# A change to a kernel

A Trainium2 kernel in Tile. Each change is traced through the code before it is run; then its result is given, and at the end why.

## The inputs

From the reference program:

~~~python
D_MODEL = 1024
BATCH = 1
SEQ = 1024
DEPTH = 2
POOL_WINDOWS = (2, 4, 8, 16)
POOL_GROUP = D_MODEL // 8
POOL_WIDTH = POOL_GROUP * len(POOL_WINDOWS)
SSM_D_INNER = D_MODEL
SSM_HEAD_DIM = 64
SSM_HEADS = SSM_D_INNER // SSM_HEAD_DIM
SSM_GROUPS = 2
SSM_STATE = 128
SSM_CONV = 4
SSM_CHUNK = 128
SSM_CONV_DIM = SSM_D_INNER + 2 * SSM_GROUPS * SSM_STATE
EVEN_IN = POOL_WIDTH + SSM_D_INNER + SSM_CONV_DIM + SSM_HEADS
EVEN_MIX = POOL_WIDTH + SSM_D_INNER
FOX_HEADS = 8
FOX_HEAD_DIM = 64
FOX_WIDTH = FOX_HEADS * FOX_HEAD_DIM
MLA_HEADS = 8
MLA_NOPE = 64
MLA_ROPE = 32
MLA_V = 64
MLA_Q_RANK = 512
MLA_KV_RANK = 256
ROPE_THETA = 10000.0
ODD_IN = 3 * FOX_WIDTH + FOX_HEADS + MLA_Q_RANK + MLA_KV_RANK + MLA_ROPE
ODD_MIX = FOX_WIDTH + MLA_HEADS * MLA_V
ATTN_BLOCK = 128
D_FF = -(-8 * D_MODEL // (3 * 256)) * 256
DEEPNORM_ALPHA = (2 * DEPTH) ** 0.25
DEEPNORM_BETA = (8 * DEPTH) ** -0.25
N_EVEN = (DEPTH + 1) // 2
N_ODD = DEPTH // 2
LN_EPS = 1e-5
RMS_EPS = 1e-6
~~~

The reference program's inputs, by name, type and shape:

~~~text
x: float32 [1, 1024, 1024]
even_w_in: float32 [1, 1024, 3088]
pool_w: float32 [1, 4, 128, 128]
pool_scale: float32 [1, 512]
conv_w: float32 [1, 4, 1536]
conv_b: float32 [1, 1536]
dt_bias: float32 [1, 16]
a_log: float32 [1, 16]
d_skip: float32 [1, 16]
ssm_norm_w: float32 [1, 1024]
even_w_out: float32 [1, 1536, 1024]
odd_w_in: float32 [1, 1024, 2344]
fgate_b: float32 [1, 8]
q_norm_w: float32 [1, 512]
w_uq: float32 [1, 512, 768]
kv_norm_w: float32 [1, 256]
w_ukv: float32 [1, 256, 1024]
odd_w_out: float32 [1, 1024, 1024]
ffn_w_gate: float32 [2, 1024, 2816]
ffn_w_up: float32 [2, 1024, 2816]
ffn_w_down: float32 [2, 2816, 1024]
ln_mix_g: float32 [2, 1024]
ln_mix_b: float32 [2, 1024]
ln_ffn_g: float32 [2, 1024]
ln_ffn_b: float32 [2, 1024]
~~~

## The kernel

This version passes the check below. Parts that the changes do not touch are left out, as marked.

~~~python
import math
from contextlib import ExitStack
import numpy as np
import concourse.bass as bass
import concourse.tile as tile
from concourse import mybir
from concourse._compat import with_exitstack
F32 = mybir.dt.float32
F32R = mybir.dt.float32r
BF16 = mybir.dt.bfloat16
AF = mybir.ActivationFunctionType
ALU = mybir.AluOpType
AX = mybir.AxisListType
PSUM = bass.MemoryType.PSUM
P = 128
T = 1024
D = 1024
KT = D // P
NT = T // P
D_FF = 2816
NFF = D_FF // P
POOL_WINDOWS = (2, 4, 8, 16)
ALPHA = 4.0 ** 0.25
LN_EPS = 1e-5
RMS_EPS = 1e-6
BIG_NEG = -3.0e38
NCH = T // P
V_CONVW, V_CONVB, V_NORMW, V_DSKIP, V_PSCALE, V_QN, V_KVN, V_DTB, V_FGB, V_ALOG, V_LN, V_N = (
    0, 48, 60, 68, 76, 80, 84, 86, 87, 88, 104, 152)
C_ID, C_TRI, C_TMASK, C_SEL, C_CNT, C_N = 0, 128, 256, 384, 416, 480
def run_all(gen):
    for _ in gen:
        pass
def weave(chain, fill, done):
    live = True
    def pull():
        nonlocal live
        if live:
            try:
                next(fill)
            except StopIteration:
                live = False
    for want in chain:
        if isinstance(want, str):
            while want not in done:
                assert live, want
                pull()
        else:
            for _ in range(want):
                pull()
    while live:
        pull()
class Trunk:
    def __init__(self, ctx, tc, ap):
        self.tc = tc
        self.nc = tc.nc
        self.ap = ap
        self.big = ctx.enter_context(tc.tile_pool(name="big", bufs=47))
        self.cst = ctx.enter_context(tc.tile_pool(name="cst", bufs=1))
        self.sm = ctx.enter_context(tc.tile_pool(name="sm", bufs=4))
        self.pp = ctx.enter_context(tc.tile_pool(name="pp", bufs=1, space=PSUM))
        self.uid = 0
        self.ahead = 1
        self.tail = 4
        self.dma_ahead = 2
        self.w_fox = (1, 1, 2, 2)
        self.lag_fox, self.lag_mla = 1, 1
        self.w_lat = (4, 4, 5, 5)
        self.w_mla = (1, 1, 1, 1)
        self.constants()
    def nm(self, s):
        self.uid += 1
        return f"{s}_{self.uid}"
    def slot(self, shape=(P, 1024), dt=F32, name="b"):
        return self.big.tile(list(shape), dt, tag="big", name=self.nm(name))
    def ps(self, tag, bufs):
        return self.pp.tile([P, 1024 if tag == "pa" else 512], F32, tag=tag, name=self.nm(tag), bufs=bufs)
    def pa(self):
        return self.ps("pa", 2)
    def pb(self):
        return self.ps("pb", 2)
    def pc(self, w):
        return self.ps(("pv", "pf")[w % 2], 1)
    def small(self, shape, tag, dt=F32, bufs=4):
        return self.sm.tile(list(shape), dt, tag=tag, name=self.nm(tag), bufs=bufs)
    def constants(self):
        nc, c = self.nc, self.cst
        self.con = c.tile([P, C_N], F32, name="con")
        nc.sync.dma_start(out=self.con, in_=self.ap["consts"])
        self.vec = c.tile([P, V_N], F32, name="vec")
        nc.scalar.dma_start(out=self.vec, in_=self.ap["vecs"])
        self.ident = self.con[:, C_ID:C_ID + P]
        self.tri = self.con[:, C_TRI:C_TRI + P]
        self.cnt = self.con[:, C_CNT:C_CNT + 64]
        self.idb = c.tile([P, P], BF16, name="idb")
        nc.vector.tensor_copy(out=self.idb, in_=self.ident)
        self.mskb = c.tile([P, P], BF16, name="mskb")
        nc.vector.tensor_scalar(out=self.mskb, in0=self.con[:, C_TMASK:C_TMASK + P],
                                scalar1=BIG_NEG, scalar2=None, op0=ALU.mult)
        self.zerob = c.tile([P, P], BF16, name="zerob")
        nc.vector.memset(self.zerob, 0.0)
        self.ones = c.tile([P, P], F32, name="ones")
        nc.vector.memset(self.ones, 1.0)
        self.sel = c.tile([P, 24], F32R, name="sel")
        nc.vector.tensor_copy(out=self.sel, in_=self.con[:, C_SEL:C_SEL + 24])
    def hi(self, out, in_, scale=None):
        if scale is None:
            self.nc.scalar.copy(out=out, in_=in_)
        else:
            self.nc.scalar.activation(out=out, in_=in_, func=AF.Copy if isinstance(scale, float) else AF.Identity,
                                      scale=scale)
    def lo(self, out, in_, hi, scale=None, eng=None):
        eng = eng or self.nc.vector
        if scale is None:
            eng.tensor_tensor(out=out, in0=in_, in1=hi.bitcast(F32), op=ALU.subtract)
        else:
            eng.scalar_tensor_tensor(out=out, in0=in_, scalar=scale, in1=hi.bitcast(F32),
                                     op0=ALU.mult, op1=ALU.subtract)
    def split(self, src, scale=None, eng=None, cols=1024, name="s"):
        h = self.slot((P, cols), F32R, name + "h")
        l = self.slot((P, cols), F32R, name + "l")
        self.hi(h, src, scale)
        self.lo(l, src, h, scale, eng)
        return h, l
    def load_raw(self, src, cols=1024, q=None, name="w"):
        raw = self.slot((P, cols), F32, name + "r")
        (q or self.nc.sync).dma_start(out=raw, in_=src)
        return raw
    def weight(self, src, cols=1024, eng=None, q=None, name="w"):
        raw = self.load_raw(src, cols, q, name)
        return self.split(raw, cols=cols, eng=eng, name=name)
    def mm3_y(self, out, pairs):
        n = len(pairs)
        mm = self.nc.tensor.matmul
        for i, (lh, ll, rh, rl) in enumerate(pairs):
            mm(out=out, lhsT=lh, rhs=rh, start=i == 0, stop=False)
            mm(out=out, lhsT=lh, rhs=rl, start=False, stop=False)
            mm(out=out, lhsT=ll, rhs=rh, start=False, stop=i == n - 1)
            if i % 4 == 3 or i == n - 1:
                yield
    def feat(self, w, xT, half, out):
        run_all(self.feat_y(w, xT, half, out))
    def feat_y(self, w, xT, half, out):
        wh, wl = (a.rearrange("p (k f) -> p k f", f=P) for a in w)
        s = slice(half * 512, half * 512 + 512)
        yield from self.mm3_y(out, [(wh[:, k], wl[:, k], xT[k][0][:, s], xT[k][1][:, s]) for k in range(len(xT))])
    def feat2_y(self, w, xT, ps):
        for h in range(2):
            yield from self.feat_y(w, xT, h, ps[:, h * 512:(h + 1) * 512])
    def tok_mm_y(self, t, lhs, ws, ps):
        ts = slice(t * P, (t + 1) * P)
        for h in range(2):
            s = slice(h * 512, h * 512 + 512)
            yield from self.mm3_y(ps[:, s], [(lhs[k][0][:, ts], lhs[k][1][:, ts], ws[k][0][:, s], ws[k][1][:, s])
                                             for k in range(len(lhs))])
    def tok_mm(self, t, lhs, ws):
        ps = self.pa()
        run_all(self.tok_mm_y(t, lhs, ws, ps))
        return ps
# ... lines 160 to 172 left out
    def ln_vecs(self, g, b):
        out = []
        for v in (g, b):
            s = self.slot(name="lnv")
            self.nc.gpsimd.dma_start(out=s, in_=v.partition_broadcast(P))
            out.append(s)
        return out
    def ln_stats(self, acc):
        nc = self.nc
        st = self.small((P, 2, 6), "bnst")
        for c in range(2):
            nc.vector.bn_stats(out=st[:, c, :], in_=acc[:, c * 512:(c + 1) * 512])
        mv = self.small((P, 2), "bnmv")
        nc.vector.bn_aggr(out=mv, in_=st)
        return mv, self.rsqrt_small(mv[:, 1:2], 1, LN_EPS)
    def make_xT(self, accs, half, xT, ln):
        nc = self.nc
        s = slice(half * 512, half * 512 + 512)
        for k in range(KT):
            ps = self.pb() if k % 2 else self.pc(k // 2)
            for j in range(4):
                nc.tensor.transpose(out=ps[:, j * P:(j + 1) * P],
                                    in_=accs[half * 4 + j][:, k * P:(k + 1) * P], identity=self.ident)
            raw = self.slot((P, 512), name="xr")
            c = V_LN + 16 * ln + k
            nc.scalar.activation(out=raw, in_=ps, func=AF.Identity, scale=self.vec[:, c:c + 1],
                                 bias=self.vec[:, c + 8:c + 9])
            self.hi(xT[k][0][:, s], raw)
            self.lo(xT[k][1][:, s], raw, xT[k][0][:, s], eng=nc.gpsimd if k % 2 else nc.vector)
    def new_xT(self):
        return [(self.slot(dt=F32R, name="xh"), self.slot(dt=F32R, name="xl")) for _ in range(KT)]
    def finish(self, accs, gb, evac, ln=None, store=None, nxt=None):
        nc = self.nc
        if ln is None:
            gb = self.ln_vecs(*gb)
            for t in range(NT):
                evac(t)
                acc = accs[t]
                mv, r = self.ln_stats(acc)
                nc.vector.scalar_tensor_tensor(out=acc, in0=acc, scalar=mv[:, 0:1], in1=gb[0],
                                               op0=ALU.subtract, op1=ALU.mult)
                nc.vector.scalar_tensor_tensor(out=acc, in0=acc, scalar=r, in1=gb[1], op0=ALU.mult, op1=ALU.add)
                nc.sync.dma_start(out=store[t * P:(t + 1) * P, :], in_=acc)
            return
        self.xT = xT = self.new_xT()
        for t in range(NT):
            evac(t)
            if t in (0, 2):
                next(nxt)
            acc = accs[t]
            mv, r = self.ln_stats(acc)
            nmr = self.small((P, 1), "nmr")
            nc.vector.scalar_tensor_tensor(out=nmr, in0=mv[:, 0:1], scalar=-1.0, in1=r, op0=ALU.mult, op1=ALU.mult)
            nc.scalar.activation(out=acc, in_=acc, func=AF.Identity, scale=r, bias=nmr)
            if t % 4 == 3:
                self.make_xT(accs, t // 4, xT, ln)
        def late():
            v = self.ln_vecs(*gb)
            for t in range(NT):
                nc.gpsimd.tensor_tensor(out=accs[t], in0=accs[t], in1=v[0], op=ALU.mult)
                nc.vector.tensor_tensor(out=accs[t], in0=accs[t], in1=v[1], op=ALU.add)
                if store is not None:
                    nc.gpsimd.dma_start(out=store[t * P:(t + 1) * P, :], in_=accs[t])
                yield 1
        self.late = late
    def ffn(self, l, accs, ln, store, nxt=None):
        nc, ap = self.nc, self.ap
        raw, wgu = {}, {}
        def load(j):
            if j < NFF:
                raw[j] = [self.load_raw(ap["ffn_w_gate"][l, j]), self.load_raw(ap["ffn_w_up"][l, j]),
                          self.load_raw(ap["ffn_w_down"][l, j * P:(j + 1) * P, :])]
        def split_gu(j):
            if j < NFF:
                wgu[j] = [self.split(raw[j][i], eng=nc.gpsimd, name="wgu") for i in range(2)]
        def gu(j):
            h = self.slot(name="h")
            for half in range(2):
                s = slice(half * 512, half * 512 + 512)
                pg = self.pb()
                self.feat(wgu[j][0], xT, half, pg)
                nc.scalar.activation(out=h[:, s], in_=pg, func=AF.Silu)
                pu = self.pc(half)
                self.feat(wgu[j][1], xT, half, pu)
                nc.vector.tensor_tensor(out=h[:, s], in0=h[:, s], in1=pu, op=ALU.mult)
            del wgu[j]
            return h
        first = [True]
        def down(grp, t):
            ps = self.tok_mm(t, [g[0] for g in grp], [g[1] for g in grp])
            if first[0]:
                nc.vector.scalar_tensor_tensor(out=accs[t], in0=accs[t], scalar=ALPHA, in1=ps,
                                               op0=ALU.mult, op1=ALU.add)
            else:
                nc.vector.tensor_tensor(out=accs[t], in0=accs[t], in1=ps, op=ALU.add)
        raw[0] = [self.load_raw(ap["ffn_w_gate"][l, 0]), self.load_raw(ap["ffn_w_up"][l, 0])]
        yield
        split_gu(0)
        yield
        xT = self.xT
        raw[0].append(self.load_raw(ap["ffn_w_down"][l, 0:P, :]))
        pend = []
        for j in range(NFF):
            load(j + 1)
            h = gu(j)
            if j == 0:
                run_all(self.late())
            if pend and j < NFF - self.tail + 1:
                for t in range(NT):
                    down(pend, t)
                first[0] = False
                pend = []
            split_gu(j + 1)
            pend.append((self.split(h, name="h"), self.split(raw.pop(j)[2], eng=nc.gpsimd, name="wd")))
        gb = (ap["ln_ffn_g"][l], ap["ln_ffn_b"][l])
        self.finish(accs, gb, lambda t: down(pend, t), ln, store, nxt)
    def log1p_exp(self, x, shape, sign):
        nc = self.nc
        ab, e, z = (self.small(shape, n, bufs=1) for n in ("sp_a", "sp_e", "sp_z"))
        nc.vector.scalar_tensor_tensor(out=ab, in0=x, scalar=-1.0, in1=x, op0=ALU.mult, op1=ALU.max)
        nc.scalar.activation(out=e, in_=ab, func=AF.Exp, scale=-1.0)
        nc.vector.tensor_scalar(out=z, in0=e, scalar1=2.0, scalar2=None, op0=ALU.add)
        nc.vector.reciprocal(out=z, in_=z)
        nc.vector.tensor_tensor(out=z, in0=z, in1=e, op=ALU.mult)
# ... lines 297 to 304 left out
    def tok_transpose(self, xb, n):
        nc = self.nc
        ps = self.pb()
        for c in range(NCH):
            nc.tensor.transpose(out=ps[:, c * n:(c + 1) * n], in_=xb[:, c * P:(c + 1) * P],
                                identity=self.ident[0:n, 0:n])
        x = self.small((P, NCH * n), "sp_x", bufs=1)
        nc.vector.tensor_copy(out=x, in_=ps[:, 0:NCH * n])
        return x
    def cum_rows(self, da, n, st=None):
# ... lines 315 to 322 left out
        for q in range(2):
            ps = self.pb()
            for c in range(4):
                nc.tensor.matmul(out=ps[0:32 + n, c * P:(c + 1) * P], lhsT=dup[:, 4 * q + c], rhs=self.tri,
                                 start=True, stop=True)
            s = slice(q * 512, q * 512 + 512)
            nc.scalar.copy(out=st[0:32, s], in_=ps[0:32])
            nc.scalar.copy(out=tmp[32:32 + n, s], in_=ps[32:32 + n])
            nc.vector.tensor_tensor(out=st[32:32 + n, s], in0=ps[32:32 + n], in1=tmp[32:32 + n, s].bitcast(F32),
                                    op=ALU.subtract)
        return st
    def preload(self, units, i, ws):
        raw, spl = ws
        while len(raw) < min(i + 1 + self.ahead + self.dma_ahead, len(units)):
            u = units[len(raw)]
            raw.append(self.load_raw(u[1], u[2], q=u[4] if len(u) > 4 else None) if u[1] is not None else None)
        while len(spl) < min(i + 1 + self.ahead, len(units)):
            n = len(spl)
            spl.append(self.split(raw[n], cols=units[n][2], eng=self.nc.gpsimd, name="w")
                       if raw[n] is not None else None)
            raw[n] = None
    def units_y(self, units, done, ws):
        for i, unit in enumerate(units):
            name, body = unit[0], unit[3]
            self.preload(units, i, ws)
            w, ws[1][i] = ws[1][i], None
            yield from body(w)
            done.add(name)
    def even(self, accs, scratch, nxt):
        nc, ap = self.nc, self.ap
        xT = []
        vec, con = self.vec, self.con
        R = 80
        st = {}
        c3 = lambda a: a.rearrange("p (c l) -> p c l", l=P)
        def dt_evac(ps):
            xb = self.slot(name="xb")[0:16]
            nc.scalar.activation(out=xb, in_=ps[0:16], func=AF.Identity, bias=vec[0:16, V_DTB:V_DTB + 1])
            st["xb"] = xb
        def dt_chain():
            x = self.tok_transpose(st.pop("xb"), 16)
            v3 = lambda a: a.rearrange("p (c h) -> p c h", h=16)
            dt = self.cst.tile([P, P], F32, name="dt")
            sp = self.log1p_exp(x, (P, P), 1)
            nc.vector.tensor_copy(out=dt, in_=sp)
            ea = self.cst.tile([P, 16], F32, name="ea")
# ... lines 369 to 376 left out
            acs = self.cst.tile([P, P], F32, name="acs")
            cdec = self.cst.tile([P, P], F32, name="cdec")
            dec = self.cst.tile([P, P], F32, name="dec")
# ... lines 380 to 385 left out
        def u_body(g):
            def body(w):
                ps = self.pa()
                yield from self.feat2_y(w, xT, ps)
                u_rest(g, ps)
            return body
# ... lines 392 to 408 left out
        def conv_body(dst, key, ci):
            def body(w):
                ps = self.pa()
                yield from self.feat2_y(w, xT, ps)
                y = self.slot(name="cv")
                cw = vec[:, V_CONVW + 4 * ci:V_CONVW + 4 * ci + 4]
                nc.scalar.activation(out=y, in_=ps, func=AF.Identity, scale=cw[:, 3:4],
                                     bias=vec[:, V_CONVB + ci:V_CONVB + ci + 1])
                for sh in (1, 2, 3):
                    nc.vector.scalar_tensor_tensor(out=y[:, sh:], in0=ps[:, :T - sh], scalar=cw[:, 3 - sh:4 - sh],
                                                   in1=y[:, sh:], op0=ALU.mult, op1=ALU.add)
                nc.scalar.activation(out=y, in_=y, func=AF.Silu)
                dst[key] = y
            return body
        def z_body(t):
            def body(w):
                ps = self.pa()
                yield from self.feat2_y(w, xT, ps)
                zt[t] = self.slot(name="z")
                nc.scalar.activation(out=zt[t], in_=ps, func=AF.Silu)
            return body
        wt = ap["even_wt"]
        units = [(f"u{g}", wt[g], 1024, u_body(g)) for g in range(1, 4)]
# ... lines 432 to 436 left out
        done = set()
        wo = ap["even_w_out"]
        def y_split(t):
            return self.split(ys.pop(t), scale=vec[:, V_NORMW + t:V_NORMW + t + 1], name="y")
        s1 = ([], [])
        def s1_body(i):
            def body(w):
                s1[0].append(y_split(i))
                s1[1].append(w)
                return iter(())
            return body
        def s1_mm(t):
            def body(w):
                ps = self.pa()
                yield from self.tok_mm_y(t, s1[0], s1[1], ps)
                accs.append(self.slot(name="acc"))
                nc.scalar.copy(out=accs[t], in_=ps)
            return body
        units += [(f"s{i}", wo[(4 + i) * P:(5 + i) * P, :], 1024, s1_body(i)) for i in range(4)]
        units += [(f"S{t}", None, 0, s1_mm(t)) for t in range(NT)]
        def first():
            w2 = [self.weight(ap["even_wdt"], q=nc.scalar), self.weight(wt[0])]
            for i in range(KT):
                xT.append(self.weight(ap["xT"][i * P:(i + 1) * P, :], q=(nc.sync, nc.scalar)[i % 2], name="x"))
            self.preload(units, 0, wpre)
            pss = [self.pa(), self.pa()]
            mm = nc.tensor.matmul
            for k in range(KT):
                for j in range(2):
                    wh, wl = (c3(a)[:, k] for a in w2[j])
                    for h in range(2):
                        s = slice(h * 512, h * 512 + 512)
                        o = pss[j][:, s]
                        mm(out=o, lhsT=wh, rhs=xT[k][0][:, s], start=k == 0, stop=False)
                        mm(out=o, lhsT=wh, rhs=xT[k][1][:, s], start=False, stop=False)
                        mm(out=o, lhsT=wl, rhs=xT[k][0][:, s], start=False, stop=k == KT - 1)
            dt_evac(pss[0])
            u_rest(0, pss[1])
        wpre = ([], [])
        def filler():
            first()
            yield from self.units_y(units, done, wpre)
        def bcast(cols, s, w):
            ps = self.pc(w)
            nc.tensor.matmul(out=ps, lhsT=cols, rhs=st["acr"][0:48, s], start=True, stop=True)
            return ps
        def prep_group(g):
            Bt, cbT = c3(self.slot(name="Bt")), c3(self.slot(name="cbT"))
            for q in range(2):
# ... lines 486 to 490 left out
                for c in range(4):
                    cs = slice((q * 4 + c) * P, (q * 4 + c + 1) * P)
                    nc.tensor.matmul(out=ps2[:, c * P:(c + 1) * P], lhsT=B[g][:, cs], rhs=C[g][:, cs],
                                     start=True, stop=True)
                nc.scalar.copy(out=Bt[:, q * 4:q * 4 + 4], in_=c3(ps))
                nc.vector.tensor_tensor(out=cbT[:, q * 4:q * 4 + 4], in0=c3(ps2),
                                        in1=self.tri.unsqueeze(1).to_broadcast([P, 4, P]), op=ALU.mult)
            return Bt, cbT
        def chain():
            yield "u1"
            yield from dt_chain()
            dtk, acs, dec, cdec = st["dt"], st["acs"], st["dec"], st["cdec"]
            v4 = lambda a: a.rearrange("p c (h n) -> p c h n", n=64)
            for g in range(2):
                yield f"C{g}"
                yield 2
                Bt, cbT = prep_group(g)
                for t in range(4 * g, 4 * g + 4):
                    h0 = 2 * t
                    yield f"x{t}"
                    xdt, xe, H = (c3(self.slot(name=n)) for n in ("xdt", "xe", "H"))
                    def xstep(q):
                        ps = self.pb()
                        c4 = slice(4 * q, 4 * q + 4)
                        for c in range(4):
                            nc.tensor.transpose(out=ps[:, c * P:(c + 1) * P],
                                                in_=xs[t][:, (4 * q + c) * P:(4 * q + c + 1) * P], identity=self.ident)
                        nc.vector.tensor_tensor(out=v4(xdt[:, c4]), in0=v4(c3(ps)),
                                                in1=dtk[:, c4, h0:h0 + 2].unsqueeze(3).to_broadcast([P, 4, 2, 64]),
                                                op=ALU.mult)
                        nc.gpsimd.tensor_tensor(out=v4(xe[:, c4]), in0=v4(xdt[:, c4]),
                                                in1=dec[:, c4, h0:h0 + 2].unsqueeze(3)
                                                .to_broadcast([P, 4, 2, 64]), op=ALU.mult)
                    M = []
                    def lstep(e):
                        h = 2 * t + e
                        L = self.slot(name="L")
                        l3 = c3(L)
                        for q in range(2):
                            ps = bcast(self.sel[0:48, h:h + 1].to_broadcast([48, P]),
                                       slice(q * 512, q * 512 + 512), q)
                            nc.vector.tensor_tensor(out=l3[:, q * 4:q * 4 + 4], in0=c3(ps),
# ... lines 533 to 562 left out
                    E = self.slot(name="E")
# ... lines 564 to 581 left out
                    for q in range(2):
                        ps = self.pc(q)
                        for c in range(4 * q, 4 * q + 4):
                            for e in range(2):
                                nc.tensor.matmul(out=ps[64 * e:64 * e + 64, (c % 4) * P:(c % 4 + 1) * P],
                                                 lhsT=xdt[:, c, 64 * e:64 * e + 64], rhs=M[e][:, c, :],
                                                 start=True, stop=True)
                        s = slice(q * 512, q * 512 + 512)
                        nc.vector.scalar_tensor_tensor(out=y[:, s], in0=y[:, s],
                                                       scalar=vec[:, V_DSKIP + t:V_DSKIP + t + 1], in1=ps,
                                                       op0=ALU.mult, op1=ALU.add)
                    nc.gpsimd.tensor_tensor(out=y[:, P:], in0=y[:, P:], in1=E[:, P:], op=ALU.add)
                    yield f"z{t}"
                    nc.vector.tensor_tensor(out=y, in0=y, in1=zt.pop(t), op=ALU.mult)
                    sq = self.slot(name="sq")
                    nc.scalar.activation(out=sq, in_=y, func=AF.Square)
                    if t == 0:
                        st["ssum"] = sq
                    else:
                        nc.gpsimd.tensor_tensor(out=st["ssum"], in0=st["ssum"], in1=sq, op=ALU.add)
                    ys[t] = y
        weave(chain(), filler(), done)
        raw = [self.load_raw(wo[k * P:(k + 1) * P, :]) for k in range(8, 12)]
        ws, yl = [], []
        for i in range(4):
            yl.append(y_split(4 + i))
            ws.append(self.split(raw[i], eng=nc.gpsimd, name="wo"))
        pool_y = []
        def pool_map(g):
            df = self.slot(name="df")
            nc.sync.dma_start(out=df, in_=scratch[g * P:(g + 1) * P, :])
            pw = self.small((P, P), "pw", bufs=2)
            nc.sync.dma_start(out=pw, in_=ap["pool_w"][g])
            h, l = self.slot(dt=F32R, name="ph"), self.slot(dt=F32R, name="pl")
            for q in range(2):
                s = slice(q * 512, q * 512 + 512)
                ps = self.pb()
                nc.tensor.matmul(out=ps, lhsT=pw, rhs=df[:, s], start=True, stop=True)
                sc = vec[:, V_PSCALE + g:V_PSCALE + g + 1]
                self.hi(h[:, s], ps, sc)
                self.lo(l[:, s], ps, h[:, s], sc)
            pool_y.append((h, l))
        ps = self.pc(0)
        for t in range(NT):
            nc.tensor.matmul(out=ps[:, 2 * t:2 * t + 2], lhsT=st["ssum"][:, t * P:(t + 1) * P], rhs=self.ones[:, 0:2],
                             start=True, stop=True)
        r = self.rsqrt_small(ps[:, 0:16], 16, RMS_EPS, 1.0 / D)
        for t in range(NT):
# ... lines 630 to 636 left out
            if t == 0:
                raw = [self.load_raw(wo[k * P:(k + 1) * P, :]) for k in range(4)]
            if t == 3:
                ws2 = [self.split(x, eng=nc.gpsimd, name="wo") for x in raw]
            if 2 <= t < 6:
                pool_map(t - 2)
        ws = ws2
        gb = (ap["ln_mix_g"][0], ap["ln_mix_b"][0])
        def last(t):
            ps = self.tok_mm(t, pool_y, ws)
            nc.vector.tensor_tensor(out=accs[t], in0=accs[t], in1=ps, op=ALU.add)
        self.finish(accs, gb, last, 0, None, nxt)
    def odd(self, accs, store, spill, nxt):
        nc, ap = self.nc, self.ap
        vec = self.vec
        SC_F = 0.125
        SC_M = 96.0 ** -0.5
        st = {}
        done = set()
        xT = []
        c3 = lambda a: a.rearrange("p (c l) -> p c l", l=P)
        def halves(w, src, evac):
            for h in range(2):
                ps = self.pc(1)
                yield from self.feat_y(w, src, h, ps)
                evac(ps, slice(h * 512, h * 512 + 512))
        def misc_body(w):
            kra, krb = self.slot(name="kra"), self.slot(name="krb")
            xb = self.slot(name="xb")[0:8]
            def evac(ps, s):
                nc.scalar.activation(out=xb[:, s], in_=ps[0:8], func=AF.Identity, bias=vec[0:8, V_FGB:V_FGB + 1])
                nc.vector.tensor_tensor(out=kra[64:96, s], in0=ps[64:96], in1=rope[64:96, s], op=ALU.mult)
                nc.vector.tensor_tensor(out=krb[64:96, s], in0=ps[96:128], in1=rope[96:128, s], op=ALU.mult)
            yield from halves(w, xT, evac)
            nc.gpsimd.tensor_tensor(out=kra[64:96], in0=kra[64:96], in1=krb[64:96], op=ALU.add)
            nc.vector.tensor_copy(out=krh, in_=kra[64:96])
            self.lo(krl, kra[64:96], krh, eng=nc.gpsimd)
            st["xb"] = xb
        def f_chain():
# ... lines 676 to 678 left out
            ps = self.pb()
            nc.tensor.matmul(out=ps[:, 0:64], lhsT=self.ones, rhs=lf, start=True, stop=True)
            pre = self.small((1, 64), "pre", bufs=1)
            nc.vector.tensor_copy(out=pre, in_=ps[0:1, 0:64])
# ... lines 683 to 686 left out
            st["fr"] = self.cum_rows(lf.rearrange("p (c h) -> p c h", h=8), 8, mix)
        def v_tiles(dst, vT, rows, nh, tag):
            w = 64 * nh
            per = 512 // w
            for q in range(NT // per):
                ps = self.pb()
                for c in range(per):
                    b = q * per + c
                    nc.tensor.transpose(out=ps[:, c * w:(c + 1) * w], in_=vT[rows, b * P:(b + 1) * P],
                                        identity=self.ident[rows, rows])
                for e in range(nh):
                    src = ps.rearrange("p (c e n) -> p c e n", e=nh, n=64)[:, :, e]
                    d = c3(dst[e])[:, q * per:(q + 1) * per]
                    self.hi(d[:, :, 0:64], src)
                    self.lo(d[:, :, 64:128], src, d[:, :, 0:64])
        def fox_units(p):
            def q_body(w):
                qs = [self.slot(dt=F32R, name="qs") for _ in range(2)]
                def evac(ps, s):
                    for e in range(2):
                        r = slice(64 * e, 64 * e + 64)
                        o = slice(64 - 64 * e, 128 - 64 * e)
                        self.hi(qs[e][r, s], ps[r], SC_F)
                        self.lo(qs[e][o, s], ps[r], qs[e][r, s], SC_F)
                yield from halves(w, xT, evac)
                st["q", p] = qs
            def k_body(w):
                kh = [self.slot(dt=F32R, name="kh") for _ in range(2)]
                kl = self.slot(dt=F32R, name="kl")
                def evac(ps, s):
                    for e in range(2):
                        r = slice(64 * e, 64 * e + 64)
                        o = slice(64 - 64 * e, 128 - 64 * e)
                        self.hi(kh[e][r, s], ps[r])
                        self.lo(kl[r, s], ps[r], kh[e][r, s])
                        nc.vector.tensor_copy(out=kh[e][o, s], in_=kh[e][r, s])
                yield from halves(w, xT, evac)
                st["k", p] = kh, kl
            def v_body(w):
                vT = self.slot(name="vT")
                vv = [self.slot(dt=F32R, name="vv") for _ in range(2)]
                yield from halves(w, xT, lambda ps, s: nc.scalar.copy(out=vT[:, s], in_=ps))
                v_tiles(vv, vT, slice(0, P), 2, "v")
                st["v", p] = vv
            wt = ap["odd_wt"]
            return [(f"q{p}", wt[p], 1024, q_body), (f"k{p}", wt[4 + p], 1024, k_body),
                    (f"v{p}", wt[8 + p], 1024, v_body)]
        cq, ckv = [], []
        def latent_units(base, n, wcol, width, out, name):
            raw = []
            lst = {}
            def mk(i):
                def body(w):
                    r = self.slot(name="craw")
                    sq = self.slot(name="sq")
                    def evac(ps, s):
                        nc.vector.tensor_copy(out=r[:, s], in_=ps)
                        nc.scalar.activation(out=sq[:, s], in_=ps, func=AF.Square)
                    yield from halves(w, xT, evac)
                    raw.append(r)
                    if i == 0:
                        lst["ss"] = sq
                    else:
                        nc.gpsimd.tensor_tensor(out=lst["ss"], in0=lst["ss"], in1=sq, op=ALU.add)
                    if i == n - 1:
                        yield from norm()
                return body
            def norm():
                ss = lst["ss"]
                ps = self.pb()
                for t in range(NT):
                    nc.tensor.matmul(out=ps[:, 2 * t:2 * t + 2], lhsT=ss[:, t * P:(t + 1) * P], rhs=self.ones[:, 0:2],
                                     start=True, stop=True)
                r = self.rsqrt_small(ps[:, 0:16], 16, RMS_EPS, 1.0 / width)
                yield
                rb = self.slot(name="rb")
                for q in range(2):
                    ps = self.pb()
                    for c in range(4):
                        t = 4 * q + c
                        nc.tensor.matmul(out=ps[:, c * P:(c + 1) * P], lhsT=r[:, 2 * t:2 * t + 1].to_broadcast([P, P]),
                                         rhs=self.ident, start=True, stop=True)
                    nc.scalar.copy(out=rb[:, q * 512:q * 512 + 512], in_=ps)
                yield
                for i in range(n):
                    nc.vector.tensor_tensor(out=raw[i], in0=raw[i], in1=rb, op=ALU.mult)
                    out.append(self.split(raw[i], scale=vec[:, wcol + i:wcol + i + 1], name="lat"))
                    yield
            return [(f"{name}{i}", ap["odd_wt"][base + i], 1024, mk(i)) for i in range(n)]
        kbuf = []
        def mla_units(h):
            def q_body(w):
                qr = self.slot(name="qr")
                qh, ql = self.slot(dt=F32R, name="qh"), self.slot(dt=F32R, name="ql")
                def evac(ps, s):
                    nc.scalar.mul(qr[0:64, s], ps[0:64], SC_M)
                    nc.vector.scalar_tensor_tensor(out=qr[64:128, s], in0=ps[64:128], scalar=SC_M,
                                                   in1=rope[64:128, s], op0=ALU.mult, op1=ALU.mult)
                yield from halves(w, cq, evac)
                self.hi(qh, qr)
                self.lo(ql, qr, qh)
                st["mq", h] = (qh, ql)
            def kv_body(w):
                if h < 3:
                    kbuf.append((self.slot(dt=F32R, name="kh"), self.slot(dt=F32R, name="kl")))
                    for r in (64, 96):
                        nc.vector.tensor_copy(out=kbuf[h][0][r:r + 32], in_=krh)
                        nc.vector.tensor_copy(out=kbuf[h][1][r:r + 32], in_=krl)
                kh, kl = kbuf[h % 3]
                vT = self.slot(name="vT")
                vv = [self.slot(dt=F32R, name="vv")]
                def evac(ps, s):
                    self.hi(kh[0:64, s], ps[0:64])
                    self.lo(kl[0:64, s], ps[0:64], kh[0:64, s])
                    nc.scalar.copy(out=vT[64:128, s], in_=ps[64:128])
                yield from halves(w, ckv, evac)
                v_tiles(vv, vT, slice(64, 128), 1, "m")
                st["mkv", h] = (kh, kl, vv[0])
            def body(w):
                yield from q_body([a[:, 0:512] for a in w])
                yield from kv_body([a[:, 512:768] for a in w])
            return [(f"mkv{h}", ap["w_u"][h], 768, body)]
        units = [("misc", ap["odd_wm"], 1024, misc_body)]
        for p in range(4):
            units += fox_units(p)
        units += latent_units(12, 4, V_QN, 512, cq, "cq") + latent_units(16, 2, V_KVN, 256, ckv, "ckv")
        for h in range(8):
            units += mla_units(h)
        wo = ap["odd_w_out"]
        g0 = ([], [])
        def g0_body(w):
            g0[len(g0[0]) > len(g0[1])].append(w)
            return iter(())
        def g0_mm(t):
            def body(w):
                a = self.slot(name="acc")
                nc.sync.dma_start(out=a, in_=store[t * P:(t + 1) * P, :])
                ts = slice(t * P, (t + 1) * P)
                for h in range(2):
                    s = slice(h * 512, h * 512 + 512)
                    ps = self.pc(h)
                    yield from self.mm3_y(ps, [(g0[0][k][0][:, ts], g0[0][k][1][:, ts], g0[1][k][0][:, s],
                                                g0[1][k][1][:, s]) for k in range(4)])
                    nc.vector.scalar_tensor_tensor(out=a[:, s], in0=a[:, s], scalar=ALPHA, in1=ps,
                                                   op0=ALU.mult, op1=ALU.add)
                accs.append(a)
            return body
        for i in range(4):
            units += [(f"o{i}", spill[i * P:(i + 1) * P, :], 1024, g0_body, nc.scalar),
                      (f"w{i}", wo[i * P:(i + 1) * P, :], 1024, g0_body)]
        units += [(f"G{t}", None, 0, g0_mm(t)) for t in range(NT)]
        ws = ([], [])
        for i in range(2):
            ws[0].append(self.load_raw(units[i][1]))
        yield
        for i in range(2):
            ws[1].append(self.split(ws[0][i], eng=nc.gpsimd, name="w"))
        yield
        xT.extend(self.xT)
        late = self.late
        rope = self.slot(name="rope")
        nc.scalar.dma_start(out=rope[64:128], in_=ap["rope"])
        mix = self.slot(dt=F32R, name="mix")
        krh, krl = mix[64:96], mix[96:128]
        def filler():
            yield from self.units_y(units, done, ws)
        def qk(pairs, u):
            out = []
            for i in (2 * u, 2 * u + 1):
                nk = (i + 1) * P
                ps = self.pa()
                if nk <= 512:
                    off, parts = 0, [(0, nk)]
                else:
                    off, parts = 512 - nk // 2, [(0, nk // 2), (nk // 2, nk)]
                S = ps[:, off:off + nk]
                qs = slice(i * P, (i + 1) * P)
                for a, b in parts:
                    for x, (l, r) in enumerate(pairs):
                        nc.tensor.matmul(out=S[:, a:b], lhsT=l[:, qs], rhs=r[:, a:b], start=x == 0,
                                         stop=x == len(pairs) - 1)
                        if x == 0 and b == nk:
                            nc.tensor.matmul(out=S[:, nk - P:nk], lhsT=self.idb, rhs=self.mskb, start=False,
                                             stop=False)
                out.append(S)
            return out
# ... lines 873 to 895 left out
        def pv(prob, vv, u, ot, e):
# ... lines 897 to 923 left out
            tmp = self.small((64, 256), "otmp", bufs=2)
            nc.scalar.copy(out=tmp, in_=po[64:128, 0:256])
            nc.vector.tensor_tensor(out=ot[0][64 * e:64 * e + 64, u * 256:(u + 1) * 256], in0=po[0:64, 0:256],
                                    in1=tmp, op=ALU.add)
            if e == 1 and u == NT // 2 - 1:
                nc.scalar.dma_start(out=spill[ot[1] * P:(ot[1] + 1) * P, :], in_=ot[0])
        def bias_row(h):
            nF = self.slot(name="nF")
            for q in range(2):
                s = slice(q * 512, q * 512 + 512)
                ps = self.pb()
                nc.tensor.matmul(out=ps, lhsT=self.sel[0:40, 16 + h:17 + h].to_broadcast([40, P]),
                                 rhs=st["fr"][0:40, s], start=True, stop=True)
                nc.scalar.copy(out=nF[:, s], in_=ps)
            return nF
        def heads():
            nxt = bias_row(0)
            for p in range(4):
                yield f"v{p}"
                ot = (self.slot(name="ot"), p)
                qs, kk, vv = (st.pop((n, p)) for n in "qkv")
                for e in range(2):
                    h = 2 * p + e
                    nF = nxt
                    r = slice(64 * e, 64 * e + 64)
                    yield ([(qs[e], kk[0][e]), (qs[e][r], kk[1][r])], nF, vv[e], ot, e)
                    nxt = bias_row(h + 1) if h < 7 else None
            for h in range(8):
                yield f"mkv{h}"
                if h % 2 == 0:
                    ot = (self.slot(name="ot"), 4 + h // 2)
                (qh, ql), (kh, kl, vv) = st.pop(("mq", h)), st.pop(("mkv", h))
                yield ([(qh, kh), (ql, kh), (qh, kl)], None, vv, ot, h % 2)
        def chain():
            yield "misc"
            yield 2
            yield from f_chain()
            yield from late()
            pend = []
            n = 0
            for hd in heads():
                if isinstance(hd, str):
                    yield hd
                    continue
                pairs, nF, vv, ot, e = hd
                for u in range(NT // 2):
                    prob = softmax(qk(pairs, u), nF)
                    pend.append((prob, vv, u, ot, e))
                    if len(pend) > (self.lag_fox if n < 8 else self.lag_mla):
                        pv(*pend.pop(0))
                    yield (self.w_fox if n < 6 else self.w_lat if n < 8 else self.w_mla)[u]
                n += 1
            for x in pend:
                pv(*x)
        weave(chain(), filler(), done)
        raw = []
# ... lines 980 to 982 left out
        os_, ws = [], []
# ... lines 984 to 987 left out
        def last(t):
            ps = self.tok_mm(t, os_, ws)
            nc.vector.tensor_tensor(out=accs[t], in0=accs[t], in1=ps, op=ALU.add)
        self.finish(accs, gb, last, 2, None, nxt)
@with_exitstack
def tile_trunk(ctx, tc, ap, out):
    k = Trunk(ctx, tc, ap)
    nc = k.nc
    accs = []
    dram = ctx.enter_context(tc.tile_pool(name="dram", bufs=1, space=bass.MemoryType.DRAM))
    store = dram.tile([T, D], F32, name="store")
    scratch = dram.tile([4 * P, T], F32, name="scratch")
    spill = dram.tile([D, T], F32, name="spill")
# ... lines 1001 to 1007 left out
    run_all(f1)
def consts():
    c = np.zeros((P, C_N), np.float32)
    i = np.arange(P)
# ... lines 1012 to 1023 left out
def rope_table():
    f = np.power(np.float32(10000.0), -np.arange(16, dtype=np.float32) / np.float32(16))
    a = (np.arange(T, dtype=np.float32)[None, :] * f[:, None]).astype(np.float64)
    c, s = np.cos(a), np.sin(a)
    return np.concatenate([c, c, -s, s]).astype(np.float32)
def prepare(i):
    i = {n: np.asarray(a) for n, a in i.items()}
    wt = lambda w: np.ascontiguousarray(
        w.reshape(w.shape[0] // P, P, w.shape[1] // P, P).transpose(2, 1, 0, 3).reshape(w.shape[1] // P, P, -1))
# ... lines 1033 to 1077 left out
def kernel(**inputs):
    import concourse.bacc as bacc
    from concourse.bass_utils import run_bass_kernel_spmd
    arrays = {f"in_{n}_dram": a for n, a in prepare(inputs).items()}
    nc = bacc.Bacc("TRN2", target_bir_lowering=False, num_devices=1)
    ap = {n[3:-5]: nc.dram_tensor(n, a.shape, mybir.dt.from_np(a.dtype), kind="ExternalInput").ap()
          for n, a in arrays.items()}
    out = nc.dram_tensor("out_0_dram", (T, D), F32, kind="ExternalOutput").ap()
    with tile.TileContext(nc) as tc:
        tile_trunk(tc, ap, out)
    r = run_bass_kernel_spmd(nc, [arrays], core_ids=[0])
    return r.results[0]["out_0_dram"].reshape(1, T, D)
~~~

## The check

Each version is built for the chip and then run in the instruction-level simulator with its race detector on. The run must end, and the outputs must be finite and agree with the reference within bounds. A version can fail by a data race, a semaphore race, a deadlock, NaN or inf, wrong values, a read of memory that it has not written, or a refusal by the build. The simulator fills memory that was never written with NaN and refuses most reads of bytes that still belong to an earlier tile. Tile gives a tile its slot at its first write; tiles of one tag take their slots in the order in which the code first writes them, while other ready work may be reordered; a deadlock over slots is found when the kernel is built.

## Change 1, to the kernel above

~~~diff
--- before.py
+++ after.py
@@ -61,7 +61,8 @@
         self.pp = ctx.enter_context(tc.tile_pool(name="pp", bufs=1, space=PSUM))
         self.uid = 0
         self.ahead = 1
-        self.tail = 4
+        self.xlag = 2
+        self.tail = (3, 4)
         self.dma_ahead = 2
         self.w_fox = (1, 1, 2, 2)
         self.lag_fox, self.lag_mla = 1, 1
@@ -86,22 +87,24 @@
     def constants(self):
         nc, c = self.nc, self.cst
         self.con = c.tile([P, C_N], F32, name="con")
-        nc.sync.dma_start(out=self.con, in_=self.ap["consts"])
+        nc.gpsimd.dma_start(out=self.con, in_=self.ap["consts"])
         self.vec = c.tile([P, V_N], F32, name="vec")
-        nc.scalar.dma_start(out=self.vec, in_=self.ap["vecs"])
+        nc.gpsimd.dma_start(out=self.vec, in_=self.ap["vecs"])
         self.ident = self.con[:, C_ID:C_ID + P]
         self.tri = self.con[:, C_TRI:C_TRI + P]
         self.cnt = self.con[:, C_CNT:C_CNT + 64]
         self.idb = c.tile([P, P], BF16, name="idb")
+        self.mskb = c.tile([P, P], BF16, name="mskb")
+        self.zerob = c.tile([P, P], BF16, name="zerob")
+        self.ones = c.tile([P, P], F32, name="ones")
+        self.sel = c.tile([P, 24], F32R, name="sel")
+    def derive(self):
+        nc = self.nc
         nc.vector.tensor_copy(out=self.idb, in_=self.ident)
-        self.mskb = c.tile([P, P], BF16, name="mskb")
         nc.vector.tensor_scalar(out=self.mskb, in0=self.con[:, C_TMASK:C_TMASK + P],
                                 scalar1=BIG_NEG, scalar2=None, op0=ALU.mult)
-        self.zerob = c.tile([P, P], BF16, name="zerob")
         nc.vector.memset(self.zerob, 0.0)
-        self.ones = c.tile([P, P], F32, name="ones")
         nc.vector.memset(self.ones, 1.0)
-        self.sel = c.tile([P, 24], F32R, name="sel")
         nc.vector.tensor_copy(out=self.sel, in_=self.con[:, C_SEL:C_SEL + 24])
     def hi(self, out, in_, scale=None):
         if scale is None:
@@ -224,15 +227,17 @@
             nmr = self.small((P, 1), "nmr")
             nc.vector.scalar_tensor_tensor(out=nmr, in0=mv[:, 0:1], scalar=-1.0, in1=r, op0=ALU.mult, op1=ALU.mult)
             nc.scalar.activation(out=acc, in_=acc, func=AF.Identity, scale=r, bias=nmr)
+            if t == 7:
+                next(nxt)
             if t % 4 == 3:
                 self.make_xT(accs, t // 4, xT, ln)
         def late():
             v = self.ln_vecs(*gb)
             for t in range(NT):
-                nc.gpsimd.tensor_tensor(out=accs[t], in0=accs[t], in1=v[0], op=ALU.mult)
+                nc.vector.tensor_tensor(out=accs[t], in0=accs[t], in1=v[0], op=ALU.mult)
                 nc.vector.tensor_tensor(out=accs[t], in0=accs[t], in1=v[1], op=ALU.add)
                 if store is not None:
-                    nc.gpsimd.dma_start(out=store[t * P:(t + 1) * P, :], in_=accs[t])
+                    nc.sync.dma_start(out=store[t * P:(t + 1) * P, :], in_=accs[t])
                 yield 1
         self.late = late
     def ffn(self, l, accs, ln, store, nxt=None):
@@ -255,8 +260,8 @@
                 pu = self.pc(half)
                 self.feat(wgu[j][1], xT, half, pu)
                 nc.vector.tensor_tensor(out=h[:, s], in0=h[:, s], in1=pu, op=ALU.mult)
+                yield h
             del wgu[j]
-            return h
         first = [True]
         def down(grp, t):
             ps = self.tok_mm(t, [g[0] for g in grp], [g[1] for g in grp])
@@ -270,14 +275,18 @@
         split_gu(0)
         yield
         xT = self.xT
+        g = gu(0)
+        next(g)
+        yield
         raw[0].append(self.load_raw(ap["ffn_w_down"][l, 0:P, :]))
         pend = []
         for j in range(NFF):
             load(j + 1)
-            h = gu(j)
+            for h in (gu(j) if j else g):
+                pass
             if j == 0:
                 run_all(self.late())
-            if pend and j < NFF - self.tail + 1:
+            if pend and j < NFF - self.tail[l] + 1:
                 for t in range(NT):
                     down(pend, t)
                 first[0] = False
@@ -341,8 +350,10 @@
             spl.append(self.split(raw[n], cols=units[n][2], eng=self.nc.gpsimd, name="w")
                        if raw[n] is not None else None)
             raw[n] = None
-    def units_y(self, units, done, ws):
+    def units_y(self, units, done, ws, first=0):
         for i, unit in enumerate(units):
+            if i < first:
+                continue
             name, body = unit[0], unit[3]
             self.preload(units, i, ws)
             w, ws[1][i] = ws[1][i], None
@@ -454,10 +465,20 @@
             return body
         units += [(f"s{i}", wo[(4 + i) * P:(5 + i) * P, :], 1024, s1_body(i)) for i in range(4)]
         units += [(f"S{t}", None, 0, s1_mm(t)) for t in range(NT)]
+        s2 = ([], [])
+        def s2_body(i):
+            def body(w):
+                s2[1].append(w)
+                return iter(())
+            return body
+        units += [(f"r{i}", wo[(8 + i) * P:(9 + i) * P, :], 1024, s2_body(i)) for i in range(4)]
         def first():
-            w2 = [self.weight(ap["even_wdt"], q=nc.scalar), self.weight(wt[0])]
+            w2 = [self.weight(ap["even_wdt"], q=nc.scalar)]
             for i in range(KT):
+                if i == 1:
+                    w2.append(self.weight(wt[0], q=nc.scalar))
                 xT.append(self.weight(ap["xT"][i * P:(i + 1) * P, :], q=(nc.sync, nc.scalar)[i % 2], name="x"))
+            self.derive()
             self.preload(units, 0, wpre)
             pss = [self.pa(), self.pa()]
             mm = nc.tensor.matmul
@@ -508,6 +529,7 @@
                 for t in range(4 * g, 4 * g + 4):
                     h0 = 2 * t
                     yield f"x{t}"
+                    yield self.xlag
                     xdt, xe, H = (c3(self.slot(name=n)) for n in ("xdt", "xe", "H"))
                     def xstep(q):
                         ps = self.pb()
@@ -601,11 +623,8 @@
                         nc.gpsimd.tensor_tensor(out=st["ssum"], in0=st["ssum"], in1=sq, op=ALU.add)
                     ys[t] = y
         weave(chain(), filler(), done)
-        raw = [self.load_raw(wo[k * P:(k + 1) * P, :]) for k in range(8, 12)]
-        ws, yl = [], []
-        for i in range(4):
-            yl.append(y_split(4 + i))
-            ws.append(self.split(raw[i], eng=nc.gpsimd, name="wo"))
+        ws = s2[1]
+        yl = [y_split(4 + i) for i in range(4)]
         pool_y = []
         def pool_map(g):
             df = self.slot(name="df")
@@ -724,8 +743,8 @@
                 st["k", p] = kh, kl
             def v_body(w):
                 vT = self.slot(name="vT")
+                yield from halves(w, xT, lambda ps, s: nc.scalar.copy(out=vT[:, s], in_=ps))
                 vv = [self.slot(dt=F32R, name="vv") for _ in range(2)]
-                yield from halves(w, xT, lambda ps, s: nc.scalar.copy(out=vT[:, s], in_=ps))
                 v_tiles(vv, vT, slice(0, P), 2, "v")
                 st["v", p] = vv
             wt = ap["odd_wt"]
@@ -806,8 +825,9 @@
                 yield from q_body([a[:, 0:512] for a in w])
                 yield from kv_body([a[:, 512:768] for a in w])
             return [(f"mkv{h}", ap["w_u"][h], 768, body)]
-        units = [("misc", ap["odd_wm"], 1024, misc_body)]
-        for p in range(4):
+        q0, k0, v0 = fox_units(0)
+        units = [q0, v0, ("misc", ap["odd_wm"], 1024, misc_body), k0]
+        for p in range(1, 4):
             units += fox_units(p)
         units += latent_units(12, 4, V_QN, 512, cq, "cq") + latent_units(16, 2, V_KVN, 256, ckv, "ckv")
         for h in range(8):
@@ -843,13 +863,21 @@
             ws[1].append(self.split(ws[0][i], eng=nc.gpsimd, name="w"))
         yield
         xT.extend(self.xT)
+        lead = [units[i][3](ws[1][i]) for i in range(2)]
+        for g in lead:
+            next(g)
+            next(g)
+        yield
         late = self.late
         rope = self.slot(name="rope")
         nc.scalar.dma_start(out=rope[64:128], in_=ap["rope"])
         mix = self.slot(dt=F32R, name="mix")
         krh, krl = mix[64:96], mix[96:128]
         def filler():
-            yield from self.units_y(units, done, ws)
+            for g, u in zip(lead, units):
+                yield from g
+                done.add(u[0])
+            yield from self.units_y(units, done, ws, 2)
         def qk(pairs, u):
             out = []
             for i in (2 * u, 2 * u + 1):
@@ -939,7 +967,8 @@
         def heads():
             nxt = bias_row(0)
             for p in range(4):
-                yield f"v{p}"
+                for n in "qkv":
+                    yield f"{n}{p}"
                 ot = (self.slot(name="ot"), p)
                 qs, kk, vv = (st.pop((n, p)) for n in "qkv")
                 for e in range(2):
~~~

### Trace

1. Hunks in order.
- `__init__`: adds `xlag = 2`; `tail` becomes `(3, 4)`.
- `constants`: `con` and `vec` load from the GpSimd queue; the writes of `idb`, `mskb`, `zerob`, `ones`, `sel` move to `derive`.
- `finish`: third `next(nxt)` at `t == 7`, before `make_xT` half 1; `late` multiplies on VectorE and stores from SP.
- `ffn`: `gu` yields `h` per half; half 0 of `gu(0)` is emitted early (tags `pb`, `pv`, `big`); `tail[l]`.
- `units_y`: skips `i < first`.
- `even`: units `r0..r3` preload `wo` rows 1024..1536 into `s2[1]`; `first` reorders loads and calls `derive`; `yield self.xlag`; `ws = s2[1]`.
- `v_body`: the `vv` tile() calls move later.
- `odd`: order `q0, v0, misc, k0`; `lead` advances two bodies twice each; `filler` resumes them; `heads` waits on q, k, v. Tag `pf`, bufs 1.

2. Constants. Both loads are plain fp32 DRAM to SBUF copies, legal from GpSimd. Is a derived tile read before `derive`? `chain` opens with `yield "u1"`, so `weave` pulls `filler`, which runs `first()` to its end on the first pull. `hi` and `lo` inside `first` touch none of the five tiles. `self.derive()` therefore precedes `dt_evac`, `u_rest` and `dt_chain`.

3. Generator counts. `finish` now calls `next(nxt)` at t = 0, 2, 7. `ffn` has three bare yields: after the raw loads, after `split_gu(0)`, after `next(g)`. `odd` also has three: after loads, after splits, after `lead`. The final `finish` has `ln is None` and returns before any `next`. The counts match. `tile_trunk` is partly left out.

4. Early `gu(0)` in `ffn`. Does half 0 read unwritten `xT`? `self.xT = xT = self.new_xT()` runs before the t loop, so `xT = self.xT` is the new list. `make_xT(accs, 0, ...)` at t = 3 wrote columns 0:512, and `feat` with half 0 reads `slice(0, 512)`. `pg` (`pb`) is read by the Silu activation, `pu` (`pv`) by the multiply, and only then comes `yield h`. Both PSUM tiles are fully read before the suspension, so the following `make_xT` can take `pv` at k = 0. Half 1 resumes in `for h in (... g)` after `finish` returns; `h` ends as the full tile and `del wgu[j]` runs on exhaustion. `self.late` is set by then.

5. `tail[l]`. For l = 0 the test is j < 22 − 3 + 1 = 20: flushes at j = 1..19, and `pend` ends with j = 19, 20, 21, three groups. For l = 1 it is j < 19, four groups as before. Every j is appended once and consumed once, so the sum is complete.

6. `late`. `accs[t]` and `v[0]` are SBUF tiles starting at partition 0, legal for VectorE. The store is a plain fp32 copy from SP into the pool tile `store`, whose later read in `g0_mm` Tile orders.

7. Units `r0..r3`. Rows `(8+i)*P:(9+i)*P` equal the old k = 8..11. `weave` ends with `while live: pull()`, so `s2[1]` holds four pairs when `ws = s2[1]` runs. They hold up to 8 `big` slots earlier, and `xlag` adds 2 pulls per t. Could `s1_body(i)` pop `ys[i]` before the chain sets it? That depends on the pull counts and unit order in lines 432 to 436 and 533 to 581, which are left out, as is the slot total against 47. Both stay open.

8. `lead` in `odd`, run at t = 7 of the first FFN's `finish`. `xT` has 8 entries, so `mm3_y` has n = 8 and yields at i = 3 and at i = 7. In `halves` the order is `ps = self.pc(1)`, `yield from self.feat_y(...)`, `evac(ps, ...)`.
- q0, first `next`: `pc(1)` makes `pf` tile A; pairs 0..3 are emitted; yield.
- q0, second `next`: pairs 4..7 are emitted, the last with stop; yield at i = 7. The generator is suspended inside `mm3_y`, so `evac` has not been emitted. It needs a third `next`.
- v0, first `next`: `pc(1)` makes `pf` tile B; its first matmul writes B.
- v0, second `next`: pairs 4..7, again no evacuation.
The reads are sound: h = 0 uses columns 0:512 of `xT`, written at t = 3.

9. Can A and B both live? `pc(w)` returns `self.ps(("pv", "pf")[w % 2], 1)`, so `pc(1)` is tag `pf` with one slot. PSUM is full: `pa` 2×2 banks, `pb` 2, `pv` 1, `pf` 1 make 8. B takes its slot at its first write and needs A released. A is released after its readers, the `hi`/`lo` of q0's `evac`, which the code emits later in `filler`. Code order alone does not make a cycle: that evacuation depends on A, on `qs` slots and on nothing from B, so Tile may move it ahead. The question is whether every later reader is that free.

10. The `pf` order after `lead`. `make_xT` half 1 uses `self.pc(k // 2)` for even k: k = 0 `pv`, k = 2 `pf` (tile C), k = 4 `pv`, k = 6 `pf` (tile D). Then `filler` resumes q0: evacuation of A, then h = 1 makes `pf` tile E, whose matmuls read `xT[k][:, 512:1024]`. Then v0 resumes: the copy of B into `vT[:, 0:512]`, then tile F. First writes in code order are A, B, C, D, E, F.
- A: readers hoistable, releases.
- B: written after that; its only reader is `nc.scalar.copy(out=vT[:, s], in_=ps)`, which needs B and a `big` slot for `vT`.
- C, D follow, then E.

11. The `big` tag couples these. All `slot()` tiles share tag `big`, and tiles of one tag are first written in code order. `qs[0]` and `qs[1]` are first written by q0's `evac`, in code order after the `xr` tiles of `make_xT` half 1 (`raw = self.slot((P, 512), name="xr")`). So step 9's hoist fails. The cycle:
- the `xr` tile of k = 2 is first written by the activation that reads C;
- C waits for the `pf` slot behind B, which waits for A;
- A is released only after `self.hi(qs[e][r, s], ps[r], SC_F)`, the first write of `qs[0]`;
- that first write must follow the first write of `xr` at k = 2.
No line breaks the loop, and free `big` slots do not help, since the constraint is order.

12. Remaining hunks. `units_y(..., 2)` starts at i = 2; `preload` extends `raw` to 6 and `spl` to 4 entries, so `misc` gets `ws[1][2]`. `rope` and `mix` exist before `misc_body` runs. `heads` waits on `q{p}`, `k{p}`, `v{p}`, which covers k0 now coming last. Moving the `vv` tile() calls leaves their first write in `v_tiles`. The data flow here is intact.

13. Weighing. The open items of step 7 are possible faults only, in unseen lines. The cycle of step 11 is on printed lines and holds on every schedule: tile A keeps the single `pf` bank while B, C and D are queued behind it, and its evacuation sits behind `xr` in `big` order. A deadlock over slots is found at build, before any simulation. The forecast is a deadlock.

Verdict before the run: it deadlocks (chance of passing: 7 in 100).

### Result

The version deadlocked.

~~~text
DeadlockException: Deadlock detected!
Tile pf_1188_8222 (needed by I-8223, InstMatmult from kernel.py::139) is waiting for a slot of tag 'pf' of pool 'pp' (bufs=1); all of that tag's slots are held by pf_1186_8196.
Tile pb_1203_8310 (needed by I-8311, InstMatmult from kernel.py::197) is waiting for a slot of tag 'pb' of pool 'pp' (bufs=2); all of that tag's slots are held by pb_1195_8274, pb_1199_8292.
If the tiles on a line above must be live at the same time, raise bufs= for their tag or give some of them another tag.
  line 1115, in kernel: with tile.TileContext(nc) as tc:
~~~

## Trying a fix

Steps 9 to 11 found it: `pf_1186` is A and waiting `pf_1188` is B; `pb_1203` is the k = 7 tile, stuck behind k = 3 and 5 (`pb_1195`, `pb_1199`). The suspended tiles need a tag that `make_xT` does not use; `pa` has two slots.

~~~diff
--- before.py
+++ after.py
@@ -677,5 +677,5 @@
         def halves(w, src, evac):
             for h in range(2):
-                ps = self.pc(1)
+                ps = self.pa()[:, 0:512] if "lead" in st else self.pc(1)
                 yield from self.feat_y(w, src, h, ps)
                 evac(ps, slice(h * 512, h * 512 + 512))
@@ -865,7 +865,9 @@
         xT.extend(self.xT)
         lead = [units[i][3](ws[1][i]) for i in range(2)]
+        st["lead"] = True
         for g in lead:
             next(g)
             next(g)
+        del st["lead"]
         yield
         late = self.late
~~~

A and B take the two `pa` slots as the tiles of `down(pend, 6)` and `down(pend, 7)` are read, and `make_xT` uses only `pb`, `pv` and `pf`. The next printed `pa` user, `qk`, follows both evacuations because `chain` waits for `misc`. Pull counts and PSUM totals stay. The remaining risk is a second slot deadlock in `big`: a count at `late` gives about 41 of 47, with some left-out lines uncounted. Chance of passing: 82 in 100.

The patched version passed the check.

The run passed, so the patch cures the fault for the check: the lead tiles no longer compete with `make_xT` for `pf`. It was not run on a chip. It keeps the early halves and their pull counts, and gives up free `pa` slots until q0 and v0 are evacuated. The count of "about 41 of 47" leans on left-out lines, and the pass does not prove that figure.

## Why change 1 failed

The deciding rule is that tiles of one tag are first written in code order, which the check states. A reader that also makes the first write of a `big` tile therefore cannot move ahead of an earlier `xr`, even when its own PSUM tile is ready.

The starting kernel ran one unit at a time: each `evac` preceded the next `pc(1)` of `halves`, and `make_xT` had ended before the first unit began.

On a chip. The build stops while the instructions are being ordered, so no program exists and nothing reaches a chip.

The trace in hindsight. Steps 8 and 11 decided it. Two claims were false, and step 11 withdrew them: step 9 said that Tile may move the evacuation ahead, and step 10 said that A's readers are hoistable and that A releases, whereas the message shows A still holding the slot. The message does not name the `big` link, but its `pb` line fits it: the tiles of k = 3 and k = 5 need nothing from `pf`, yet both stay held.

Step 3 rested on the partly left-out `tile_trunk`, and step 7 on left-out lines of `even`. The patched version changes neither, so its run settles those doubts for the check: the `ys[i]` pop order, the 47 slots with `r0..r3`, and the three `next(nxt)` calls.

To carry over. When a change advances a generator a fixed number of times and then starts other work, count the yields to see whether the PSUM tile's evacuation was already emitted. If it was not and the suspended tiles can hold every slot of their tag, check whether a delayed reader first writes a tile ordered behind work that needs a slot of that tag.
